# Two-block sequence model with gated, attention, mLSTM and SSD mixers

A Trainium2 kernel in raw Bass, and a series of changes to it. Each change is traced through the code, then its result is given.

The sync engine streams weight pairs into a ring of three `raw` slots. The scalar engine rounds each pair into `whi`, the vector engine puts the remainder in `wlo`, and the tensor engine multiplies both with the split activations into the PSUM slots `pp`. A `Stream` object on each of the last three engines walks the pairs through windows, and the scalar and vector engines evacuate the previous pair after preparing a later one, while mixer work runs in between on the five banks of `pm`. Each block ends in a feed-forward part that repeats two up pairs and one down pair, twice a trip, in a loop of four trips. Semaphores such as `hi_ready`, `lo_ready` and `pair_done` count pairs over the whole run, and named semaphores order the mixers.

## The inputs

The reference program's inputs, by name, type and shape:

~~~text
x: float32 [1, 256, 1024]
norm_mix_pre: float32 [1, 1024]
w_in: float32 [1, 1024, 6672]
gla_w_g2: float32 [1, 16, 256]
gla_b_g: float32 [1, 256]
gla_norm: float32 [1, 128]
pool_w: float32 [1, 4, 128, 128]
pool_scale: float32 [1, 512]
w_branch_a: float32 [1, 512, 1024]
w_branch_b: float32 [1, 512, 1024]
w_branch_c: float32 [1, 512, 1024]
w_out: float32 [1, 1024, 1024]
norm_mix_post: float32 [1, 1024]
norm_ffn_pre: float32 [1, 1024]
ffn_w_gate: float32 [1, 1024, 2816]
ffn_w_up: float32 [1, 1024, 2816]
ffn_w_down: float32 [1, 2816, 1024]
norm_ffn_post: float32 [1, 1024]
norm1_g_2: float32 [1, 1024]
w_in_2: float32 [1, 1024, 13336]
hg_lb_logits_2: float32 [1, 1024]
hg_norm_g_2: float32 [1, 128]
ml_conv_w_2: float32 [1, 4, 1024]
ml_conv_b_2: float32 [1, 1024]
ml_gate_b_2: float32 [1, 8]
ml_norm_g_2: float32 [1, 256]
mb_conv_w_2: float32 [1, 4, 2048]
mb_conv_b_2: float32 [1, 2048]
mb_dt_bias_2: float32 [1, 16]
mb_a_log_2: float32 [1, 16]
mb_d_2: float32 [1, 16]
mb_norm_g_2: float32 [1, 1024]
w_br_hg_2: float32 [1, 1024, 1024]
w_br_ml_2: float32 [1, 1024, 1024]
w_br_mb_2: float32 [1, 1024, 1024]
w_out_2: float32 [1, 1024, 1024]
norm2_g_2: float32 [1, 1024]
w_up_2: float32 [1, 1024, 5632]
ffn_conv_w_2: float32 [1, 3, 5632]
ffn_conv_b_2: float32 [1, 5632]
w_down_2: float32 [1, 2816, 1024]
final_g_2: float32 [1024]
~~~

## The kernel

This version passes the check below. Parts that the changes do not touch are left out, as marked.

~~~python
import concourse.bass as bass
from concourse import mybir
from contextlib import ExitStack
import numpy as np
F32 = mybir.dt.float32
F32R = mybir.dt.float32r
I32 = mybir.dt.int32
ACT = mybir.ActivationFunctionType
ALU = mybir.AluOpType
AX = mybir.AxisListType
T = 256
D = 1024
KT = D // 128
FF = 2816
FT = FF // 128
PW = 2048
EPS = 1e-6
NEG = -1e30
RING = 3
LEVELS = [128, 64, 32, 16, 8, 4, 2, 1]
GQ, GK, GR, GV = 0, 2, 4, 8
MQ, MK, MV = 12, 16, 20
PU, GATE1 = 24, 28
HQ, HFG, HI, HG, HK = 0, 8, 16, 24, 48
LQ, LK, LV, LO = 32, 36, 40, 24
XS, XB, XC, XZ = 0, 8, 12, 16
GATE2 = [32, 40, 32]
SQ = 40
RMS_T, RCP_T = 38, 39
OUT = 0
POOL_TILES = 53
# ... lines 32 to 60 left out
)
N1, N2, NF = len(PAIRS1), len(PAIRS2), FT + FT // 2
FFN1 = N1
BLK2 = N1 + NF
FFN2 = BLK2 + N2
NPAIRS = FFN2 + NF
PAIR = dict(enumerate(PAIRS1)) | {BLK2 + n: s for n, s in enumerate(PAIRS2)}
# ... lines 68 to 71 left out
COLS = {}
# ... lines 73 to 79 left out
NCOLS = _n
CIDENT, CONES, CMASK, CMASKT, CLEVEL = 0, 128, 384, 512, 640
CALIBI, CALCOL, CHEAD, CINV = 640 + 8 * 128, 640 + 8 * 128 + 256, 640 + 8 * 128 + 272, 640 + 8 * 128 + 303
NCONST = CINV + 64
def constants():
    c = np.zeros((128, NCONST), np.float32)
    s, t = np.arange(128)[:, None], np.arange(128)[None, :]
    c[:, CIDENT:CIDENT + 128] = np.eye(128)
    c[:, CONES:CONES + 256] = 1.0
    c[:, CMASK:CMASK + 128] = np.where(s <= t, 0.0, NEG)
# ... lines 90 to 102 left out
def build(nc, stream, xT, cols, consts, g1w, g2w, poolw, ifw, dtw, rows, out, STOP=99):
    ctx = ExitStack()
    with ctx:
        def sb(name, shape, dt=F32):
            return ctx.enter_context(nc.sbuf_tensor(name, shape, dt))
        sems = {}
        def S(name):
            if name not in sems:
                sems[name] = ctx.enter_context(nc.semaphore(name))
            return sems[name]
        raw = sb("raw", [128, RING, PW])
        whi = sb("whi", [128, RING, PW], F32R)
        wlo = sb("wlo", [128, RING, PW], F32R)
        X = sb("X", [128, KT, T])
        HF = sb("HF", [128, KT, T])
        XH = sb("XH", [128, KT, T], F32R)
        XL = sb("XL", [128, KT, T], F32R)
        y_at = nc.sbuf_base
        Y = sb("Y", [128, 32, T], F32R)
        U = nc.alloc_sbuf_tensor_at("U", [128, 16, T], F32, offset=y_at + 16 * T * 4)
        P = sb("P", [128, POOL_TILES, T])
        C = sb("C", [128, NCONST])
        PC = sb("PC", [128, NCOLS])
        G1W = sb("G1W", [128, KT * 16])
        IFW = sb("IFW", [128, KT * 8])
        DTW = sb("DTW", [128, KT * 16])
        RW = sb("RW", [36, 8])
        SC = sb("SC", [128, 128])
        R = sb("R", [36, 7 * T])
        SM = R[0:16, 0:3 * T]
        LR = R[32:36, 0:6 * T].rearrange("p (a t) -> p a t", a=6)
        DR = R[0:16, 3 * T:7 * T].rearrange("p (a t) -> p a t", a=4)
        RMS, RCP = P[:, RMS_T, :], P[:, RCP_T, :]
        G2W, PLW = U[0:16, 4:5, :].rearrange("p a t -> p (a t)"), U[:, 6:8, :].rearrange("p a t -> p (a t)")
        pp = [ctx.enter_context(nc.psum_tensor(f"pp{i}", [128, 512], F32)) for i in range(RING)]
        pm = ctx.enter_context(nc.psum_tensor("pm", [128, 5 * 512], F32))
        arrived = [S(f"weights_arrived{i}") for i in range(RING)]
        hi_ready, lo_ready, pair_done = (S(n) for n in ("hi_ready", "lo_ready", "pair_done"))
        conv_started = S("conv_started")
        ident = C[:, CIDENT:CIDENT + 128]
        ones = C[:, CONES:CONES + 128]
        def col(name, i=0):
            return PC[:, COLS[name] + i:COLS[name] + i + 1]
        block = ctx.enter_context(nc.Block())
        self = dict(locals())
        @block.sync
# ... lines 149 to 166 left out
                sp.wait_ge(lo_ready, p - RING + 1)
                load(p, p % RING)
            sp.wait_ge(S("result_ready"), 8)
            sp.dma_start(out, P[:, 8:16, :]).then_inc(S("result_stored"), 16)
            sp.wait_ge(S("result_stored"), 16)
        parts = {}
        for engine in ("tensor", "scalar", "vector", "gpsimd"):
            parts[engine] = engine
        program(nc, block, S, self, STOP)
def program(nc, block, S, L, STOP):
    raw, whi, wlo, X, HF, XH, XL, Y, P, C, PC = (L[k] for k in "raw whi wlo X HF XH XL Y P C PC".split())
    G1W, IFW, DTW, G2W, PLW, RW, RMS, RCP, SM, SC = (L[k] for k in "G1W IFW DTW G2W PLW RW RMS RCP SM SC".split())
    pp, pm, arrived, hi_ready, lo_ready, pair_done, conv_started = (
        L[k] for k in "pp pm arrived hi_ready lo_ready pair_done conv_started".split())
    ident, ones, col = L["ident"], L["ones"], L["col"]
    def bank(n):
        return pm[:, n * 512:(n + 1) * 512]
    def split_hi(act, p, slot, turn):
        act.wait_ge(arrived[slot], turn * 16 + 16)
        if not isinstance(p, int) or p >= RING:
            act.wait_ge(pair_done, p - (RING - 1))
        act.activation(whi[:, slot, :], raw[:, slot, :], ACT.Copy).then_inc(hi_ready, 1)
    def split_lo(dve, p, slot):
        dve.wait_ge(hi_ready, p + 1)
# ... lines 191 to 228 left out
    def evac_act(act, p, spec):
# ... lines 230 to 233 left out
        if kind == "copy":
            act.activation(P[:, at:at + 2, :], ps[:, :].rearrange("p (a t) -> p a t", a=2), ACT.Copy,
                           scale=arg).then_inc(S("act_taken"), 1)
        elif kind == "tanh":
            act.activation(P[:, at:at + 2, :], ps[:, :].rearrange("p (a t) -> p a t", a=2), ACT.Tanh,
                           scale=arg).then_inc(S("act_taken"), 1)
        elif kind == "copyA":
            act.activation(P[:, at:at + arg + 1:arg, :], ps[:, :].rearrange("p (a t) -> p a t", a=2),
                           ACT.Copy).then_inc(S("act_taken"), 1)
        elif kind == "conv":
            for h in range(2):
# ... lines 245 to 302 left out
    def wait_evac(eng, p):
        found = {}
        for x in PAIR:
            if x <= p:
                who, n = taken(x)
                found[who] = n
        for who, n in found.items():
            eng.wait_ge(S(who), n)
# ... lines 311 to 338 left out
        def go(self, n=1):
            for _ in range(n):
                p = self.p
                if p >= self.stop:
                    return
                if self.who == "pe":
                    if p - RING in PAIR:
                        who, n = taken(p - RING)
                        self.eng.wait_ge(S(who), n)
                    pair_matmuls(self.eng, p, p % RING, PAIR[p][0])
                else:
                    self.ahead(p)
                    if p > self.first:
                        self.evac(p - 1)
                self.p += 1
        def window(self, first, n):
            assert self.p == first, (self.p, first)
            self.first, self.stop = first, first + n
        def finish(self):
            self.go(self.stop - self.p)
            if self.who != "pe":
                self.evac(self.stop - 1)
    def norm_pe(pe, n):
        for k in range(KT):
            if k % 2 == 0:
                pe.wait_ge(S("norm_squares"), 4 * n + k // 2 + 1)
            i = pe.matmul(bank(0)[:, 0:256], ones, P[:, SQ + k, :], start=k == 0, stop=k == KT - 1)
        i.then_inc(S("norm_sums"), 1)
    def norm_act(act, n, src, split):
        for k in range(0, KT, 2):
            act.activation(P[:, SQ + k:SQ + k + 2, :], src[:, k:k + 2, :], ACT.Square).then_inc(S("norm_squares"), 1)
        act.wait_ge(S("norm_sums"), n + 1)
        act.activation(RMS[:, :], bank(0)[:, 0:256], ACT.Sqrt, bias=SC[:, 127:128], scale=1.0 / D).then_inc(S("norm_rms"), 1)
        if split is not None:
            for k in range(0, KT, 2):
                act.wait_ge(S("norm_tiles"), 8 * split + k + 2)
                act.activation(XH[:, k:k + 2, :], HF[:, k:k + 2, :], ACT.Copy).then_inc(S("x_hi"), 1)
    def norm_dve(dve, n, src, gain, split, dst=None, done=None):
        dve.wait_ge(S("norm_rms"), n + 1)
        link(dve, dve.reciprocal(RCP[:, :], RMS[:, :]))
        for k in range(KT):
            if split is not None:
                dve.scalar_tensor_tensor(HF[:, k, :], src[:, k, :], col(gain, k), RCP[:, :], ALU.mult, ALU.mult)\
                   .then_inc(S("norm_tiles"), 1)
            elif done:
                dve.scalar_tensor_tensor(dst[:, k, :], src[:, k, :], col(gain, k), RCP[:, :], ALU.mult, ALU.mult)\
                   .then_inc(S(done), 1)
            else:
                link(dve, dve.scalar_tensor_tensor(src[:, k, :], src[:, k, :], col(gain, k), RCP[:, :], ALU.mult, ALU.mult))
                dve.tensor_tensor(X[:, k, :], X[:, k, :], src[:, k, :], ALU.add).then_inc(S("x_updated"), 1)
        if split is not None:
            lo_parts(dve, 4 * splits[split])
    splits = {0: 0, 1: 2, 2: 3, 3: 5}
    mixes = {1: 1, 2: 4}
    def lo_parts(dve, base, scale=1.0):
        for k in range(0, KT, 2):
            dve.wait_ge(S("x_hi"), base + k // 2 + 1)
            dve.scalar_tensor_tensor(XL[:, k:k + 2, :], HF[:, k:k + 2, :], scale, XH[:, k:k + 2, :].bitcast(F32),
                                     ALU.mult, ALU.subtract).then_inc(S("x_lo"), 1)
    def mix_act(act, b):
        for k in range(0, KT, 2):
            act.wait_ge(S(f"mixed_ready{b}"), k + 2 if b == 1 else k // 2 + 1)
            act.activation(XH[:, k:k + 2, :], HF[:, k:k + 2, :], ACT.Copy, scale=0.5).then_inc(S("x_hi"), 1)
    def x_ready(pe, rewrite):
        pe.wait_ge(S("x_lo"), 4 * rewrite + 4)
    L.update({k: v for k, v in locals().items() if k != "L"})
    mixers(nc, block, S, L, STOP)
def mixers(nc, block, S, L, STOP):
    (X, HF, XH, XL, Y, P, C, PC, G1W, IFW, DTW, G2W, PLW, RW, RMS, RCP, SM, SC, U, LR, DR, pp, pm, bank, ident, ones,
     col, link, Stream, pair_done, conv_started, hi_ready, lo_ready, norm_pe, norm_act, norm_dve, lo_parts,
     mix_act, x_ready, mixes, three_passes, whi, wlo, raw, arrived, split_hi, split_lo) = (
# ... lines 410 to 441 left out
    def gated_pe(pe, r, st):
        g = gated(r)
        if r == 0:
            pe.wait_ge(S("g1_copied"), 1)
            for t in range(2):
                i = pe.matmul(bank(3)[:, t * 256:t * 256 + 256], G2W[:, t * 128:t * 128 + 128], SM[0:16, 0:256], start=True, stop=True)
            i.then_inc(S("logit_ready"), 1)
        for n in range(9):
            if n == 0:
                pe.wait_ge(S("gated_inputs_ready"), r + 1)
            else:
                pe.wait_ge(S("gated_z_ready"), 2 * (8 * r + n))
            if n >= 2 or r:
                pe.wait_ge(S("scores_taken"), 9 * r + n - 1 if n >= 2 else 9 * r)
            if n <= 1 and r:
                pe.wait_ge(S("gated_y_done"), r)
            st.go(1 if n % 2 or r == 0 and n < 6 else 0)
            b0 = 1024 * (n % 2)
            for h in range(4):
                tile, j = divmod(h, g["hp"])
                rows = slice(j * g["dk"], (j + 1) * g["dk"])
                at_h = b0 + score_slot(g, h) * 256
                if n == 1:
                    i = pe.matmul(pm[:, at_h:at_h + 128], g["z"][rows, tile, 0:128],
                                  g["z"][rows, tile, 128:256], start=True, stop=True)
                    continue
                for u in range(2):
                    at = slice(u * 128, u * 128 + 128)
                    lhs, rhs = (g["k"], g["q"]) if n == 0 else (g["z"], g["z"])
                    i = pe.matmul(pm[:, at_h + u * 128:at_h + u * 128 + 128], lhs[rows, tile, at],
                                  rhs[rows, tile, at], start=True, stop=True)
            i.then_inc(S("scores_ready"), 1)
        pe.wait_ge(S("scores_taken"), 9 * r + 9)
        for h in range(4):
            o = pm[:, h * 256:h * 256 + 256]
            pe.matmul(o, g["v"](0, h), a_words(g, h)[:, 0:256], start=True, stop=False)
            i = pe.matmul(o[:, 128:256], g["v"](1, h), a_words(g, h)[:, 256:384], start=False, stop=True)
        i.then_inc(S("gated_o_ready"), 1)
        st.go(1)
        pe.wait_ge(S("gated_squares"), r + 1)
        for h in range(4):
            i = pe.matmul(bank(2)[0:4, 0:256], head_of(4, h), g["z_sq"][:, h, :] if "z_sq" in g else HF[:, 4 + h, :],
                          start=h == 0, stop=h == 3)
        i.then_inc(S("gated_sums"), 1)
        st.go(1)
        pe.wait_ge(S("gated_rsqrt"), r + 1)
        for h in range(4):
            i = pe.matmul(bank(3 + h // 2)[:, (h % 2) * 256:(h % 2) * 256 + 256], row_sel(4, h), SM[0:4, 256:512], start=True, stop=True)
        i.then_inc(S("gated_norm_spread"), 1)
    def gated_act(act, r, st):
        g = gated(r)
        n0 = g["nt"]
        if r == 0:
            act.wait_ge(S("logit_ready"), 1)
            for t in range(2):
                act.activation(HF[:, 2 + t, :], bank(3)[:, t * 256:t * 256 + 256], ACT.Identity, bias=col("gla_b_g", t))\
                   .then_inc(S("gate_logits"), 1)
        else:
            if r == 2:
                act.wait_ge(S("gated_y_done"), 2)
            act.activation(g["z"], g["q"], ACT.Tanh, scale=0.5).then_inc(S("hg_tanh"), 1)
            act.activation(g["k"], g["b"], ACT.Tanh, scale=0.5).then_inc(S("hg_tanh"), 1)
        act.wait_ge(S("gate_abs"), r + 1)
        link(act, act.activation(g["z"], g["z"], ACT.Exp))
        act.activation(g["z"], g["z"], ACT.Ln, bias=one).then_inc(S("gate_log"), 1)
        st.go(1 if r < 2 else 0)
        for n in range(8):
            act.wait_ge(S("gated_diff_ready"), 8 * r + n + 1)
            act.wait_ge(S("scores_ready"), 9 * r + n + 1)
            half = LEVELS[n]
            d, z = blocks(g["d"], half), blocks(g["z"], half)
            act.activation(z[:, :, half:], d[:, :, half:], ACT.Exp, scale=g["scale"]).then_inc(S("gated_exp"), 1)
            act.activation(z[:, :, :half], d[:, :, :half], ACT.Exp, scale=-g["scale"]).then_inc(S("gated_exp"), 1)
            st.go(1 if n % 2 == 0 or r == 0 and n < 5 else 0)
        act.wait_ge(S("gated_exp"), 2 * (8 * r + 8))
        act.activation(GD(g), P[:, g["r"]:g["r"] + 4, :], ACT.Tanh, scale=0.5).then_inc(S("gated_r_tanh"), 1)
        act.wait_ge(S("gated_o_ready"), r + 1)
        act.activation(P[:, g["o"]:g["o"] + 4, :], pm[:, 0:1024].rearrange("p (a t) -> p a t", a=4), ACT.Copy)\
           .then_inc(S("gated_o_copied"), 1)
        act.activation(HF[:, 4:8, :], pm[:, 0:1024].rearrange("p (a t) -> p a t", a=4), ACT.Square)\
           .then_inc(S("gated_squares"), 1)
        st.go(1)
        act.wait_ge(S("gated_sums"), r + 1)
        act.activation(SM[0:4, 0:256], bank(2)[0:4, 0:256], ACT.Sqrt, bias=eps4[0:4], scale=4.0 / 128).then_inc(S("gated_rms"), 1)
        st.go(1)
        act.wait_ge(S("gated_y_ready"), r + 1)
        act.activation(Y[:, g["y"]:g["y"] + 4, :], P[:, g["o"]:g["o"] + 4, :], ACT.Copy).then_inc(S("gated_y_hi"), 1)
    def GD(g):
        return HF[:, 0:4, :]
    def gated_dve(dve, r, st):
# ... lines 532 to 549 left out
        A = gated_a(g).rearrange("p (h j t) -> p h j t", h=4, j=3)
# ... lines 551 to 589 left out
    def moba_pe(pe, st):
# ... lines 591 to 603 left out
        for u in range(2):
            i = pe.matmul(bank(2)[0:8, u * 128:u * 128 + 128], SC[:, 72 + 8 * u:80 + 8 * u], ident, start=True, stop=True)
        i.then_inc(S("moba_max_rows"), 1)
        pe.wait_ge(S("moba_max_copied"), 1)
# ... lines 608 to 638 left out
    def moba_act(act, st):
        st.go(2)
        for h in range(4):
            st.go(1 if h % 2 else 0)
        act.wait_ge(S("moba_max_rows"), 1)
        act.activation(SM[0:8, 0:256], bank(2)[0:8, 0:256], ACT.Copy).then_inc(S("moba_max_copied"), 1)
        for h in range(8):
            w = words(4, (h % 2) * 384, 384)
            act.wait_ge(S("moba_scores_t"), h + 1)
            if h >= 2:
                act.wait_ge(S("moba_o"), h - 1)
            for v in range(2):
                s = bank(h % 2)[:, 0:256] if v == 0 else bank(h % 2)[:, 256:384]
                act.activation(w[:, 0:256] if v == 0 else w[:, 256:384], s, ACT.Exp,
                               bias=C[:, CALCOL + v * 8 + h:CALCOL + v * 8 + h + 1]).then_inc(S("moba_exp"), 1)
            st.go(1)
        act.wait_ge(S("moba_o"), 8)
        for b in range(2):
            act.activation(P[:, 8 + 2 * b:10 + 2 * b, :], bank(3 + b).rearrange("p (a t) -> p a t", a=2), ACT.Copy)\
               .then_inc(S("moba_o_copied"), 1)
        act.wait_ge(S("moba_y"), 1)
        act.activation(Y[:, 16:20, :], P[:, 8:12, :], ACT.Copy).then_inc(S("moba_y_hi"), 1)
        act.wait_ge(S("pool_mm"), 1)
        for g in range(4):
            act.activation(P[:, g, :], pm[:, 1536 + g * 256:1792 + g * 256], ACT.Copy, scale=col("pool_scale", g))\
               .then_inc(S("pool_y"), 1)
        act.wait_ge(S("pool_y"), 4)
        act.activation(Y[:, 4:8, :], P[:, 0:4, :], ACT.Copy).then_inc(S("pool_y_hi"), 1)
    def moba_dve(dve, st):
        for h in range(8):
            dve.wait_ge(S("moba_scores"), h + 1)
            for u in range(2):
                dve.tensor_reduce(SC[:, 72 + 8 * u + h:73 + 8 * u + h], bank(h % 2)[:, u * 128:u * 128 + (u + 1) * 128],
                                  AX.X, ALU.max, negate=True).then_inc(S("moba_max"), 1)
            st.go(1 if h % 2 else 0)
# ... lines 674 to 702 left out
    def rows_pe(pe, st):
        for j in range(2):
            for k in range(KT):
                i = pe.matmul(bank(4)[32:36, j * 256:j * 256 + 256], IFW[:, k * 8 + 4 * j:k * 8 + 4 * j + 4], HF[:, k, :], start=k == 0, stop=k == KT - 1)
        for k in range(KT):
            i = pe.matmul(bank(3)[0:16, 0:256], DTW[:, k * 16:k * 16 + 16], HF[:, k, :], start=k == 0, stop=k == KT - 1)
        i.then_inc(S("rows_projected"), 1)
        st.go(3)
        pe.wait_ge(S("rows_ready"), 1)
        for v in range(2):
            at = slice(v * 128, v * 128 + 128)
            pe.matmul(bank(2)[:, v * 4:v * 4 + 4], LR[:, 2, at], C[32:36, CIDENT + 32:CIDENT + 36], start=True, stop=True)
            pe.matmul(bank(3)[:, v * 16:16 + v * 16], DR[:, 2, at], C[0:16, CIDENT:CIDENT + 16], start=True, stop=True)
            i = pe.matmul(bank(3)[:, 32 + v * 16:48 + v * 16], DR[:, 0, at], C[0:16, CIDENT:CIDENT + 16], start=True, stop=True)
        i.then_inc(S("columns_ready"), 1)
    def rows_act(act, st):
        act.wait_ge(S("rows_projected"), 1)
        act.activation(LR[:, 0, :], bank(4)[32:36, 0:256], ACT.Identity, bias=RW[32:36, 0:1]).then_inc(S("rows_biased"), 1)
        act.activation(LR[:, 1, :], bank(4)[32:36, 256:512], ACT.Identity, bias=RW[32:36, 1:2]).then_inc(S("rows_biased"), 1)
        act.activation(DR[:, 0, :], bank(3)[0:16, 0:256], ACT.Identity, bias=RW[0:16, 2:3]).then_inc(S("rows_biased"), 1)
        act.activation(RW[0:16, 4:5], RW[0:16, 3:4], ACT.Exp).then_inc(S("rows_biased"), 1)
        act.wait_ge(S("rows_abs"), 2)
        link(act, act.activation(LR[:, 4, :], LR[:, 4, :], ACT.Exp))
        link(act, act.activation(DR[:, 3, :], DR[:, 3, :], ACT.Exp))
        act.activation(LR[:, 4, :], LR[:, 4, :], ACT.Ln, bias=one[32:36]).then_inc(S("rows_log"), 1)
        act.activation(DR[:, 3, :], DR[:, 3, :], ACT.Ln, bias=one[0:16]).then_inc(S("rows_log"), 1)
        st.go(2)
        act.wait_ge(S("columns_ready"), 1)
        act.activation(SC[:, 0:8], bank(2)[:, 0:8], ACT.Copy).then_inc(S("columns_copied"), 1)
        act.activation(SC[:, 8:72], bank(3)[:, 0:64], ACT.Copy).then_inc(S("columns_copied"), 1)
        act.activation(LR[:, 5, :], LR[:, 5, :], ACT.Exp, scale=-1.0).then_inc(S("exp_minus_m"), 1)
    def rows_dve(dve, st):
        dve.wait_ge(S("rows_biased"), 4)
        dve.scalar_tensor_tensor(LR[:, 4, :], LR[:, 1, :], -1.0, LR[:, 1, :], ALU.mult, ALU.min).then_inc(S("rows_abs"), 1)
        dve.scalar_tensor_tensor(DR[:, 3, :], DR[:, 0, :], -1.0, DR[:, 0, :], ALU.mult, ALU.min).then_inc(S("rows_abs"), 1)
        st.go(1)
        dve.wait_ge(S("rows_log"), 2)
        link(dve, dve.scalar_tensor_tensor(LR[:, 4, :], LR[:, 1, :], 0.0, LR[:, 4, :], ALU.min, ALU.subtract))
        link(dve, dve.tensor_tensor_scan(LR[:, 1, :], C[32:36, CONES:CONES + 256], LR[:, 4, :], 0.0, ALU.mult, ALU.add))
        link(dve, dve.tensor_tensor(LR[:, 2, :], LR[:, 0, :], LR[:, 1, :], ALU.subtract))
        link(dve, dve.memset(LR[:, 0, :], 0.0))
        link(dve, dve.tensor_tensor_scan(LR[:, 3, :], LR[:, 2, :], LR[:, 0, :], 0.0, ALU.max, ALU.add))
        link(dve, dve.tensor_tensor(LR[:, 5, :], LR[:, 1, :], LR[:, 3, :], ALU.add))
        link(dve, dve.tensor_scalar(LR[:, 3, :], LR[:, 3, :], -1.0, None, ALU.mult))
        link(dve, dve.scalar_tensor_tensor(DR[:, 0, :], DR[:, 0, :], 0.0, DR[:, 3, :], ALU.max, ALU.add))
        link(dve, dve.tensor_scalar(DR[:, 3, :], DR[:, 0, :], RW[0:16, 4:5], -1.0, ALU.mult, ALU.mult))
        link(dve, dve.tensor_tensor_scan(DR[:, 1, :], C[0:16, CONES:CONES + 256], DR[:, 3, :], 0.0, ALU.mult, ALU.add))
        dve.tensor_scalar(DR[:, 2, :], DR[:, 1, :], -1.0, None, ALU.mult).then_inc(S("rows_ready"), 1)
        st.go(1)
    def decay_matmuls(pe, dst, rows, h, src, at=0):
        for v in range(2):
            s = dst[:, 0:256] if v == 0 else dst[:, 256:384]
            pe.matmul(s, row_sel(rows, h, at=at), src[:, v * 128:256], start=True, stop=False)
            i = pe.matmul(s[:, 0:128], ident, C[:, CMASK:CMASK + 128], start=False, stop=True)
        return i
    EW = 16
    def mlstm_pe(pe, st):
        for h in range(5):
            if h < 4:
                if h == 0:
                    pe.wait_ge(S("lm_silu"), 2)
                    pe.wait_ge(S("columns_copied"), 2)
                else:
                    pe.wait_ge(S("lm_w"), 2 * h)
                q, k = P[:, LQ + h, :], P[:, LK + h, :]
                pe.matmul(bank(0)[:, 0:256], k[:, 0:128], q, start=True, stop=True)
                pe.matmul(bank(0)[:, 256:384], k[:, 128:256], q[:, 128:256], start=True, stop=True)
                decay_matmuls(pe, bank(1), 4, h, LR[:, 3, :], 32).then_inc(S("lm_scores"), 1)
                st.go(1)
            if h:
                n = h - 1
# ... lines 774 to 796 left out
    def mlstm_act(act, st):
# ... lines 798 to 801 left out
        for h in range(4):
# ... lines 803 to 807 left out
            for v in range(2):
                at = slice(0, 256) if v == 0 else slice(256, 384)
                act.activation(e[:, at], bank(1)[:, at], ACT.Exp, bias=SC[:, v * 4 + h:v * 4 + h + 1]).then_inc(S("lm_exp"), 1)
            st.go(1)
            act.wait_ge(S("lm_h"), h + 1)
# ... lines 813 to 816 left out
            o = bank(3 + h % 2).rearrange("p (a t) -> p a t", a=2)
            act.activation(HF[:, 2 * h:2 * h + 2, :], o, ACT.Copy).then_inc(S("lm_h_copied"), 1)
            act.activation(P[:, EW + 6:EW + 8, :], o, ACT.Square).then_inc(S("lm_h_copied"), 1)
        act.wait_ge(S("lm_ms"), 1)
        act.activation(LR[:, 1, :], LR[:, 1, :], ACT.Sqrt, bias=eps4[32:36], scale=4.0 / 256).then_inc(S("lm_rms"), 1)
        st.go(1)
        for b in range(2):
            act.wait_ge(S("lm_y"), b + 1)
            act.activation(Y[:, 16 + 4 * b:20 + 4 * b, :], HF[:, 4 * b:4 * b + 4, :], ACT.Copy).then_inc(S("lm_y_hi"), 1)
    def mlstm_dve(dve, st):
        for b in range(2):
# ... lines 828 to 866 left out
    TMP, CB, MW = 24, 48, 8
    def cb_words(g):
        return words(CB, g * 384, 384) if g < 3 else words(MW, 1536, 384)
    def ssd_pe(pe, st):
# ... lines 871 to 886 left out
        for h in range(17):
            if h < 16:
                if h >= 2:
                    pe.wait_ge(S("mb_exp"), 2 * (h - 1))
                decay_matmuls(pe, bank(h % 2), 16, h, DR[:, 1, :]).then_inc(S("mb_decay"), 1)
                st.go(1)
            if h:
# ... lines 894 to 911 left out
    def ssd_act(act, st):
# ... lines 913 to 919 left out
        for g in range(4):
            act.wait_ge(S("mb_bc"), g + 1)
            act.activation(cb_words(g), bank(g % 2)[:, 0:384], ACT.Copy, scale=0.25).then_inc(S("mb_cb"), 1)
        act.wait_ge(S("mb_silu"), 6)
        for n in range(4):
            v, q = divmod(n, 2)
            act.wait_ge(S("mb_xtp"), n + 1)
            act.activation(words(TMP, v * 1024 + q * 512, 512), bank(2 + n % 2), ACT.Copy).then_inc(S("mb_xt"), 1)
        for h in range(16):
            e = words(MW, (h % 2) * 384, 384)
# ... lines 930 to 932 left out
            for v in range(2):
                at = slice(0, 256) if v == 0 else slice(256, 384)
                act.activation(e[:, at], bank(h % 2)[:, at], ACT.Exp, bias=SC[:, 8 + v * 16 + h:9 + v * 16 + h]).then_inc(S("mb_exp"), 1)
            st.go(1)
        for b in range(2):
# ... lines 938 to 943 left out
        for b in range(2):
            act.wait_ge(S("mb_yn"), b + 1)
            act.activation(Y[:, 4 * b:4 * b + 4, :], P[:, XS + 4 * b:XS + 4 * b + 4, :], ACT.Copy).then_inc(S("mb_y_hi"), 1)
    def ssd_dve(dve, st):
        for n, at in enumerate((XB, XS, XZ)):
# ... lines 949 to 952 left out
        for h in range(17):
            if h < 16:
# ... lines 955 to 959 left out
                for v in range(2):
                    at = slice(0, 256) if v == 0 else slice(256, 384)
                    dve.wait_ge(S("mb_exp"), 2 * h + v + 1)
                    dve.scalar_tensor_tensor(w[:, at], e[:, at], SC[:, 40 + v * 16 + h:41 + v * 16 + h],
                                             cb_words(h // 4)[:, at], ALU.mult, ALU.mult).then_inc(S("mb_w"), 1)
                st.go(1)
# ... lines 966 to 993 left out
def feed_forward(nc, block, S, L, STOP):
    (X, HF, XH, XL, Y, P, C, PC, SM, SC, pp, pm, bank, col, link, Stream, pair_done, hi_ready, lo_ready, norm_pe,
     norm_act, norm_dve, lo_parts, mix_act, x_ready, mixes, three_passes, whi, wlo, raw, split_hi, split_lo,
     wait_evac) = (
        L[k] for k in ("X HF XH XL Y P C PC SM SC pp pm bank col link Stream pair_done hi_ready lo_ready norm_pe "
                       "norm_act norm_dve lo_parts mix_act x_ready mixes three_passes whi wlo raw split_hi split_lo "
                       "wait_evac").split())
    moba_pe, moba_act, moba_dve, pool_pe, gated_pe, gated_act, gated_dve = (
        L[k] for k in "moba_pe moba_act moba_dve pool_pe gated_pe gated_act gated_dve".split())
    rows_pe, rows_act, rows_dve, mlstm_pe, mlstm_act, mlstm_dve, ssd_pe, ssd_act, ssd_dve = (
        L[k] for k in "rows_pe rows_act rows_dve mlstm_pe mlstm_act mlstm_dve ssd_pe ssd_act ssd_dve".split())
    G1W = L["G1W"]
    F0 = [FFN1, FFN2]
    def up_pe(pe, b, p, slot, g):
        pe.wait_ge(lo_ready, p + 1)
        if not (isinstance(g, int) and g < 2):
            pe.wait_ge(S("up_taken" if b else "up_product"), g - 1)
        for half in range(2):
            for k in range(KT):
                at = k * 256 + half * 128
                done = three_passes(pe, pp[slot][:, half * 256:half * 256 + 256], [u[:, slot, at:at + 128] for u in (whi, wlo)],
                                    [u[:, k, :] for u in (XH, XL)], k == 0, k == KT - 1)
        done.then_inc(pair_done, 1)
    def down_pe(pe, b, p, slot, j, parity):
        pe.wait_ge(lo_ready, p + 1)
        pe.wait_ge(S("hidden_ready"), 2 * j + (FT * b + 2))
        first = isinstance(j, int) and j == 0
        last = isinstance(j, int) and j == FT // 2 - 1
        for kk in range(2):
            y = [Y[:, 4 * part + 2 * parity + kk, :] for part in range(2)]
# ... lines 1024 to 1053 left out
    def act_turn(act, b, p, slot, turn, prev):
        if prev is not None:
            g, ps_slot, par = prev
            n = g + (FT * b + 1)
            th, pr, cg, cu = temps(par % 2)
            gate, value = pp[ps_slot][:, 0:256], pp[ps_slot][:, 256:512]
            act.wait_ge(pair_done, p)
            if b == 0:
                act.activation(th, gate, ACT.Tanh, scale=0.5).then_inc(S("up_tanh"), 1)
            else:
                act.activation(cg, gate, ACT.Identity, bias=fcol("ffn_conv_b", g), scale=fcol("ffn_conv_w", g + 88)).then_inc(S("up_conv"), 1)
                act.activation(cu, value, ACT.Identity, bias=fcol("ffn_conv_b", g + 22), scale=fcol("ffn_conv_w", g + 110)).then_inc(S("up_conv"), 1)
        if turn is not None:
            split_hi(act, p + 2, slot, turn)
        if prev is not None:
            if b:
                act.wait_ge(S("up_taken"), g + 1)
                act.activation(th, cg, ACT.Tanh, scale=0.5).then_inc(S("up_tanh"), 1)
            act.wait_ge(S("up_product"), n)
            act.activation(Y[:, par, :], pr, ACT.Copy).then_inc(S("hidden_hi"), 1)
    def dve_turn(dve, b, p, slot, turn, prev):
        if prev is not None:
            g, ps_slot, par = prev
            n = g + (FT * b + 1)
            th, pr, cg, cu = temps(par % 2)
            gate, value = pp[ps_slot][:, 0:256], pp[ps_slot][:, 256:512]
            if b == 0:
                dve.wait_ge(S("up_tanh"), n)
                dve.scalar_tensor_tensor(pr, th, 1.0, gate, ALU.add, ALU.mult).then_inc(S("up_gated"), 1)
                dve.wait_ge(S("up_gated"), n)
                dve.scalar_tensor_tensor(pr, pr, 0.5, value, ALU.mult, ALU.mult).then_inc(S("up_product"), 1)
            else:
                dve.wait_ge(S("up_conv"), 2 * g + 2)
                for k in (1, 0):
                    lag = 2 - k
                    for c, src, off in ((cg, gate, 0), (cu, value, 22)):
                        i = dve.scalar_tensor_tensor(c[:, lag:], src[:, 0:256 - lag], fcol("ffn_conv_w", g + (44 * k + off)),
                                                     c[:, lag:], ALU.mult, ALU.add)
                        if k == 0 and off:
                            i.then_inc(S("up_taken"), 1)
                            dve.wait_ge(S("up_taken"), g + 1)
                        else:
                            i.then_inc(S("up_taps"), 1)
                            dve.wait_ge(S("up_taps"), 3 * g + (1 + (0 if k else 2) + (1 if off else 0)))
        if turn is not None:
            split_lo(dve, p + 2, slot)
        if prev is not None:
            if b:
                dve.wait_ge(S("up_tanh"), n)
                dve.scalar_tensor_tensor(pr, th, 1.0, cg, ALU.add, ALU.mult).then_inc(S("up_gated"), 1)
                dve.wait_ge(S("up_gated"), n)
                dve.scalar_tensor_tensor(pr, pr, 0.5, cu, ALU.mult, ALU.mult).then_inc(S("up_product"), 1)
            dve.wait_ge(S("hidden_hi"), n)
            dve.tensor_tensor(Y[:, 4 + par, :], pr, Y[:, par, :].bitcast(F32), ALU.subtract).then_inc(S("hidden_ready"), 1)
    def ffn_side(eng, b, turn_fn):
        f = F0[b]
        def turn(p, n, g=None):
            at = f + n + 2
            loaded = at // RING if isinstance(p, int) else None
            prev = None if g is None else (g, (f + n - 1) % RING, g % 4)
            turn_fn(eng, b, p, at % RING, loaded if at < NPAIRS else None, prev)
        turn(f, 0)
        turn(f + 1, 1, 0)
        turn(f + 2, 2, 1)
        turn(f + 3, 3, 2)
        turn(f + 4, 4)
        with eng.Fori(0, 4) as i:
            for j, g in enumerate((3, 4, None, 5, 6, None)):
                n = 5 + j
                at = f + n + 2
                prev = None if g is None else (i * 4 + g, (f + n - 1) % RING, g % 4)
                turn_fn(eng, b, i * 6 + (f + n), at % RING, i * 2 + at // RING, prev)
        turn(f + 29, 29, 19)
        turn(f + 30, 30, 20)
        turn(f + 31, 31)
        turn(f + 32, 32, 21)
# ... lines 1130 to 1132 left out
    def _(pe):
# ... lines 1134 to 1136 left out
        pe.wait_ge(S("norm_tiles"), 8)
        for w in ("G1W", "G2W", "PLW", "IFW", "DTW"):
            pe.wait_ge(S(f"loaded_{w}"), 16)
        for k in range(KT):
            i = pe.matmul(bank(4)[0:16, 0:256], G1W[:, k * 16:k * 16 + 16], HF[:, k, :], start=k == 0, stop=k == KT - 1)
        i.then_inc(S("g1_ready"), 1)
        x_ready(pe, 0)
        st.window(0, 6)
        st.finish()
        if STOP == 0:
            return
        st.window(6, 6)
        wait_evac(pe, 5)
        gated_pe(pe, 0, st)
        st.finish()
        if STOP == 1:
            return
        st.window(12, 14)
        wait_evac(pe, 11)
        moba_pe(pe, st)
        pool_pe(pe, st)
        st.finish()
        if STOP == 2:
            return
        st.window(26, 6)
        pe.wait_ge(S("gated_y_done"), 1)
        pe.wait_ge(S("y1_ready"), 2)
        st.finish()
        x_ready(pe, 1)
        st.window(32, 4)
        st.finish()
        norm_pe(pe, 1)
        norm_pe(pe, 2)
        x_ready(pe, 2)
        if STOP == 3:
            return
        ffn_pe(pe, 0)
        norm_pe(pe, 3)
        norm_pe(pe, 4)
# ... lines 1176 to 1180 left out
        rows_pe(pe, st)
        st.finish()
        if STOP == 5:
            return
        st.window(BLK2 + 12, 12)
        wait_evac(pe, BLK2 + 11)
        gated_pe(pe, 1, st)
        gated_pe(pe, 2, st)
        st.finish()
        if STOP == 6:
            return
        st.window(BLK2 + 24, 16)
        wait_evac(pe, BLK2 + 23)
        mlstm_pe(pe, st)
        st.finish()
        if STOP == 7:
            return
        st.window(BLK2 + 40, 20)
        wait_evac(pe, BLK2 + 39)
        pe.wait_ge(S("gated_y_done"), 3)
        pe.wait_ge(S("lm_y_done"), 2)
        ssd_pe(pe, st)
        st.finish()
        if STOP == 8:
            return
        st.window(BLK2 + 60, 4)
        pe.wait_ge(S("mb_y_done"), 2)
        st.finish()
        x_ready(pe, 4)
        st.window(BLK2 + 64, 4)
        st.finish()
        norm_pe(pe, 5)
        x_ready(pe, 5)
        if STOP == 9:
            return
        ffn_pe(pe, 1)
        norm_pe(pe, 6)
    @block.scalar
    def _(act):
        st = Stream(act, "act")
        act.wait_ge(S("x_loaded"), 16)
        act.wait_ge(S("cols_loaded"), 16)
        act.wait_ge(S("scalars_set"), 4)
        norm_act(act, 0, X, 0)
        st.start()
        act.wait_ge(S("g1_ready"), 1)
        act.activation(SM[0:16, 0:256], bank(4)[0:16, 0:256], ACT.Copy).then_inc(S("g1_copied"), 1)
        st.window(0, 6)
        st.finish()
        if STOP == 0:
            return
        st.window(6, 6)
        wait_evac(act, 5)
        gated_act(act, 0, st)
        st.finish()
        if STOP == 1:
            return
        st.window(12, 14)
        wait_evac(act, 11)
        moba_act(act, st)
        st.finish()
        if STOP == 2:
            return
        st.window(26, 6)
        st.finish()
        mix_act(act, 1)
        st.window(32, 4)
        st.finish()
        wait_evac(act, 35)
        norm_act(act, 1, P[:, OUT:OUT + 8, :], None)
        act.wait_ge(S("x_updated"), 8)
        norm_act(act, 2, X, 1)
        if STOP == 3:
            return
        ffn_side(act, 0, act_turn)
        act.wait_ge(pair_done, BLK2)
        for q in range(4):
            act.activation(P[:, OUT + 2 * q:OUT + 2 * q + 2, :], acc(q), ACT.Copy).then_inc(S("ffn_out"), 1)
        act.wait_ge(S("ffn_out"), 4)
        norm_act(act, 3, P[:, OUT:OUT + 8, :], None)
        act.wait_ge(S("x_updated"), 16)
        norm_act(act, 4, X, 2)
        if STOP == 4:
# ... lines 1264 to 1280 left out
        st.finish()
        if STOP == 7:
            return
        st.window(BLK2 + 40, 20)
        wait_evac(act, BLK2 + 39)
        ssd_act(act, st)
        st.finish()
        if STOP == 8:
            return
        st.window(BLK2 + 60, 4)
        st.finish()
        mix_act(act, 2)
        st.window(BLK2 + 64, 4)
        st.finish()
        wait_evac(act, BLK2 + 67)
        norm_act(act, 5, X, 3)
        if STOP == 9:
            return
        ffn_side(act, 1, act_turn)
        act.wait_ge(S("x_final"), 4)
        norm_act(act, 6, X, None)
    @block.vector
    def _(dve):
        st = Stream(dve, "dve")
        for n, v in ((127, EPS), (126, 4 * EPS), (125, 1.0), (124, 16 * EPS)):
            dve.memset(SC[:, n:n + 1], v).then_inc(S("scalars_set"), 1)
        dve.wait_ge(S("consts_loaded"), 16)
        dve.wait_ge(S("cols_loaded"), 16)
# ... lines 1309 to 1318 left out
        st.finish()
        if STOP == 1:
            return
        st.window(12, 14)
        wait_evac(dve, 11)
        moba_dve(dve, st)
        st.finish()
        if STOP == 2:
            return
        st.window(26, 6)
        wait_evac(dve, 25)
        st.finish()
        lo_parts(dve, 4 * mixes[1], 0.5)
        st.window(32, 4)
        st.finish()
        norm_dve(dve, 1, P[:, OUT:OUT + 8, :], "norm_mix_post", None)
        norm_dve(dve, 2, X, "norm_ffn_pre", 1)
        if STOP == 3:
            return
        ffn_side(dve, 0, dve_turn)
        norm_dve(dve, 3, P[:, OUT:OUT + 8, :], "norm_ffn_post", None)
        norm_dve(dve, 4, X, "norm1_g", 2)
        if STOP == 4:
            return
        st.p = BLK2
        st.window(BLK2, 12)
        dve.wait_ge(S("loaded_RW"), 16)
        rows_dve(dve, st)
        st.finish()
        if STOP == 5:
            return
        st.window(BLK2 + 12, 12)
        wait_evac(dve, BLK2 + 11)
        gated_dve(dve, 1, st)
        gated_dve(dve, 2, st)
        st.finish()
        if STOP == 6:
            return
        st.window(BLK2 + 24, 16)
        wait_evac(dve, BLK2 + 23)
        mlstm_dve(dve, st)
        st.finish()
        if STOP == 7:
            return
        st.window(BLK2 + 40, 20)
        wait_evac(dve, BLK2 + 39)
        ssd_dve(dve, st)
        st.finish()
        if STOP == 8:
            return
        st.window(BLK2 + 60, 4)
        st.finish()
        lo_parts(dve, 4 * mixes[2], 0.5)
        st.window(BLK2 + 64, 4)
        st.finish()
        norm_dve(dve, 5, X, "norm2_g", 3)
        if STOP == 9:
            return
        ffn_side(dve, 1, dve_turn)
        dve.wait_ge(pair_done, NPAIRS)
        for q in range(4):
            dve.tensor_tensor(X[:, 2 * q:2 * q + 2, :], X[:, 2 * q:2 * q + 2, :], acc(q), ALU.add).then_inc(S("x_final"), 1)
        norm_dve(dve, 6, X, "final_g", None, P[:, 8:16, :], "result_ready")
def pair_columns(w, cols):
    return w[:, cols].reshape(KT, 128, 256).transpose(1, 0, 2).reshape(128, PW)
def weight_stream(i):
    s = np.empty((NPAIRS, 128, PW), np.float32)
# ... lines 1386 to 1440 left out
def kernel(**inputs):
# ... lines 1442 to 1463 left out
    aps = [nc.dram_tensor(k, a.shape, F32, kind="ExternalInput").ap() for k, a in arrays.items()]
    out = nc.dram_tensor("out", (128, KT, T), F32, kind="ExternalOutput").ap()
# ... lines 1466 to 1469 left out
~~~

## The check

Each version is built for the chip and then run in the instruction-level simulator with its race detector on. The run must end, and the outputs must be finite and agree with the reference within bounds. A version can fail by a data race (a PSUM bank conflict among them), a semaphore race, a deadlock, NaN or inf, wrong values, a read of memory that it has not written, or a refusal by the build. The simulator fills memory that was never written with NaN and refuses most reads of bytes that still belong to an earlier tile.

## Change 1, to the kernel above

~~~diff
--- before.py
+++ after.py
@@ -136,6 +136,7 @@
         G2W, PLW = U[0:16, 4:5, :].rearrange("p a t -> p (a t)"), U[:, 6:8, :].rearrange("p a t -> p (a t)")
         pp = [ctx.enter_context(nc.psum_tensor(f"pp{i}", [128, 512], F32)) for i in range(RING)]
         pm = ctx.enter_context(nc.psum_tensor("pm", [128, 5 * 512], F32))
+        print("sbuf left", nc.sbuf_bytes_remaining)
         arrived = [S(f"weights_arrived{i}") for i in range(RING)]
         hi_ready, lo_ready, pair_done = (S(n) for n in ("hi_ready", "lo_ready", "pair_done"))
         conv_started = S("conv_started")
@@ -173,6 +174,7 @@
         for engine in ("tensor", "scalar", "vector", "gpsimd"):
             parts[engine] = engine
         program(nc, block, S, self, STOP)
+        print("sems", len(sems))
 def program(nc, block, S, L, STOP):
     raw, whi, wlo, X, HF, XH, XL, Y, P, C, PC = (L[k] for k in "raw whi wlo X HF XH XL Y P C PC".split())
     G1W, IFW, DTW, G2W, PLW, RW, RMS, RCP, SM, SC = (L[k] for k in "G1W IFW DTW G2W PLW RW RMS RCP SM SC".split())
@@ -712,8 +714,8 @@
         for v in range(2):
             at = slice(v * 128, v * 128 + 128)
             pe.matmul(bank(2)[:, v * 4:v * 4 + 4], LR[:, 2, at], C[32:36, CIDENT + 32:CIDENT + 36], start=True, stop=True)
-            pe.matmul(bank(3)[:, v * 16:16 + v * 16], DR[:, 2, at], C[0:16, CIDENT:CIDENT + 16], start=True, stop=True)
-            i = pe.matmul(bank(3)[:, 32 + v * 16:48 + v * 16], DR[:, 0, at], C[0:16, CIDENT:CIDENT + 16], start=True, stop=True)
+            pe.matmul(bank(2)[:, 8 + v * 16:24 + v * 16], DR[:, 2, at], C[0:16, CIDENT:CIDENT + 16], start=True, stop=True)
+            i = pe.matmul(bank(2)[:, 40 + v * 16:56 + v * 16], DR[:, 0, at], C[0:16, CIDENT:CIDENT + 16], start=True, stop=True)
         i.then_inc(S("columns_ready"), 1)
     def rows_act(act, st):
         act.wait_ge(S("rows_projected"), 1)
@@ -728,8 +730,7 @@
         act.activation(DR[:, 3, :], DR[:, 3, :], ACT.Ln, bias=one[0:16]).then_inc(S("rows_log"), 1)
         st.go(2)
         act.wait_ge(S("columns_ready"), 1)
-        act.activation(SC[:, 0:8], bank(2)[:, 0:8], ACT.Copy).then_inc(S("columns_copied"), 1)
-        act.activation(SC[:, 8:72], bank(3)[:, 0:64], ACT.Copy).then_inc(S("columns_copied"), 1)
+        act.activation(SC[:, 0:72], bank(2)[:, 0:72], ACT.Copy).then_inc(S("columns_copied"), 1)
         act.activation(LR[:, 5, :], LR[:, 5, :], ACT.Exp, scale=-1.0).then_inc(S("exp_minus_m"), 1)
     def rows_dve(dve, st):
         dve.wait_ge(S("rows_biased"), 4)
@@ -761,7 +762,7 @@
             if h < 4:
                 if h == 0:
                     pe.wait_ge(S("lm_silu"), 2)
-                    pe.wait_ge(S("columns_copied"), 2)
+                    pe.wait_ge(S("columns_copied"), 1)
                 else:
                     pe.wait_ge(S("lm_w"), 2 * h)
                 q, k = P[:, LQ + h, :], P[:, LK + h, :]
@@ -1007,7 +1008,7 @@
     def up_pe(pe, b, p, slot, g):
         pe.wait_ge(lo_ready, p + 1)
         if not (isinstance(g, int) and g < 2):
-            pe.wait_ge(S("up_taken" if b else "up_product"), g - 1)
+            pe.wait_ge(S("up_taken"), g + (FT * b - 1))
         for half in range(2):
             for k in range(KT):
                 at = k * 256 + half * 128
@@ -1067,7 +1068,7 @@
             split_hi(act, p + 2, slot, turn)
         if prev is not None:
             if b:
-                act.wait_ge(S("up_taken"), g + 1)
+                act.wait_ge(S("up_taken"), n)
                 act.activation(th, cg, ACT.Tanh, scale=0.5).then_inc(S("up_tanh"), 1)
             act.wait_ge(S("up_product"), n)
             act.activation(Y[:, par, :], pr, ACT.Copy).then_inc(S("hidden_hi"), 1)
@@ -1082,6 +1083,8 @@
                 dve.scalar_tensor_tensor(pr, th, 1.0, gate, ALU.add, ALU.mult).then_inc(S("up_gated"), 1)
                 dve.wait_ge(S("up_gated"), n)
                 dve.scalar_tensor_tensor(pr, pr, 0.5, value, ALU.mult, ALU.mult).then_inc(S("up_product"), 1)
+                dve.wait_ge(S("up_product"), n)
+                dve.engine_nop().then_inc(S("up_taken"), 1)
             else:
                 dve.wait_ge(S("up_conv"), 2 * g + 2)
                 for k in (1, 0):
@@ -1091,7 +1094,7 @@
                                                      c[:, lag:], ALU.mult, ALU.add)
                         if k == 0 and off:
                             i.then_inc(S("up_taken"), 1)
-                            dve.wait_ge(S("up_taken"), g + 1)
+                            dve.wait_ge(S("up_taken"), n)
                         else:
                             i.then_inc(S("up_taps"), 1)
                             dve.wait_ge(S("up_taps"), 3 * g + (1 + (0 if k else 2) + (1 if off else 0)))
@@ -1158,12 +1161,11 @@
         st.finish()
         if STOP == 2:
             return
-        st.window(26, 6)
+        st.window(26, 10)
         pe.wait_ge(S("gated_y_done"), 1)
         pe.wait_ge(S("y1_ready"), 2)
-        st.finish()
+        st.go(6)
         x_ready(pe, 1)
-        st.window(32, 4)
         st.finish()
         norm_pe(pe, 1)
         norm_pe(pe, 2)
@@ -1287,10 +1289,9 @@
         st.finish()
         if STOP == 8:
             return
-        st.window(BLK2 + 60, 4)
-        st.finish()
+        st.window(BLK2 + 60, 8)
+        st.go(4)
         mix_act(act, 2)
-        st.window(BLK2 + 64, 4)
         st.finish()
         wait_evac(act, BLK2 + 67)
         norm_act(act, 5, X, 3)
@@ -1325,11 +1326,10 @@
         st.finish()
         if STOP == 2:
             return
-        st.window(26, 6)
+        st.window(26, 10)
         wait_evac(dve, 25)
-        st.finish()
+        st.go(7)
         lo_parts(dve, 4 * mixes[1], 0.5)
-        st.window(32, 4)
         st.finish()
         norm_dve(dve, 1, P[:, OUT:OUT + 8, :], "norm_mix_post", None)
         norm_dve(dve, 2, X, "norm_ffn_pre", 1)
@@ -1366,10 +1366,9 @@
         st.finish()
         if STOP == 8:
             return
-        st.window(BLK2 + 60, 4)
-        st.finish()
+        st.window(BLK2 + 60, 8)
+        st.go(5)
         lo_parts(dve, 4 * mixes[2], 0.5)
-        st.window(BLK2 + 64, 4)
         st.finish()
         norm_dve(dve, 5, X, "norm2_g", 3)
         if STOP == 9:
~~~

The change gathers the column matmuls in bank(2) under one copy, counts up_taken across both feed-forward blocks, and merges Stream windows around x_ready, mix_act and lo_parts. Two things are to be checked: whether every up_taken count that up_pe awaits is reached, and whether every hi_ready count awaited in the vector engine's st.go(7) and st.go(5) can arrive before the evacuations that mix_act awaits.

In `dve_turn`, block 0 runs g from 0 to 21 and adds one to up_taken per g through `dve.engine_nop().then_inc(S("up_taken"), 1)`; block 1 adds one per g on its last tap. After group g the count is g + 1 in block 0 and g + 23 in block 1. up_pe asks for g - 1 and g + 21, which group g - 2 leaves, so every count is reached.

`go` calls `self.ahead(p)` before `self.evac(p - 1)`. Splits run two pairs ahead, as `split_lo(dve, p + 2, slot)` shows where it takes over at pair 36. The scalar engine's `st.window(26, 6)` ends with pair 33 split and hi_ready at 34; `mix_act(act, 1)` then waits for mixed_ready1 up to 8. In `st.go(7)` at p = 32 the vector engine needs hi_ready at 35 for pair 34, and evac(31), which completes mixed_ready1, stands behind that wait. Neither engine moves.

`st.go(5)` has the same circle, and `rows_pe` drives bank(2) from two row tiles, a collision by the Trainium skill's PSUM page. Both come later in program order.

Verdict: it deadlocks.

Result: the version deadlocked.

~~~text
DeadlockException: Deadlock detected!
simulate(): machine quiescent with 6 timeline(s) still parked — deadlock:
  Core 0: DVE waits for ACT, ACT waits for DVE.
  The program has branches, so an instruction said to be still to come may never run.
  Core 0: DVE is stuck at I-9502 (EventSemaphore, just before kernel.py:195): hi_ready (Sem103) is 34 and must be >= 35. ACT I-8056 (Activation, kernel.py:190) would add 1, but comes 2 instructions after I-8053, where ACT is stuck; 99 more instructions would add to it.
  Core 0: ACT is stuck at I-8053 (Activation, kernel.py:403): mixed_ready1 (Sem199) is 6 and must be >= 8. DVE I-9507 (TensorTensor, kernel.py:296) would add 1, but comes 3 instructions after I-9502, where DVE is stuck; 1 more instruction would add to it.
[cut]
~~~

## Change 2, to the kernel above

~~~diff
--- before.py
+++ after.py
@@ -136,6 +136,7 @@
         G2W, PLW = U[0:16, 4:5, :].rearrange("p a t -> p (a t)"), U[:, 6:8, :].rearrange("p a t -> p (a t)")
         pp = [ctx.enter_context(nc.psum_tensor(f"pp{i}", [128, 512], F32)) for i in range(RING)]
         pm = ctx.enter_context(nc.psum_tensor("pm", [128, 5 * 512], F32))
+        print("sbuf left", nc.sbuf_bytes_remaining)
         arrived = [S(f"weights_arrived{i}") for i in range(RING)]
         hi_ready, lo_ready, pair_done = (S(n) for n in ("hi_ready", "lo_ready", "pair_done"))
         conv_started = S("conv_started")
@@ -173,6 +174,7 @@
         for engine in ("tensor", "scalar", "vector", "gpsimd"):
             parts[engine] = engine
         program(nc, block, S, self, STOP)
+        print("sems", len(sems))
 def program(nc, block, S, L, STOP):
     raw, whi, wlo, X, HF, XH, XL, Y, P, C, PC = (L[k] for k in "raw whi wlo X HF XH XL Y P C PC".split())
     G1W, IFW, DTW, G2W, PLW, RW, RMS, RCP, SM, SC = (L[k] for k in "G1W IFW DTW G2W PLW RW RMS RCP SM SC".split())
@@ -1007,7 +1009,7 @@
     def up_pe(pe, b, p, slot, g):
         pe.wait_ge(lo_ready, p + 1)
         if not (isinstance(g, int) and g < 2):
-            pe.wait_ge(S("up_taken" if b else "up_product"), g - 1)
+            pe.wait_ge(S("up_taken"), g + (FT * b - 1))
         for half in range(2):
             for k in range(KT):
                 at = k * 256 + half * 128
@@ -1067,7 +1069,7 @@
             split_hi(act, p + 2, slot, turn)
         if prev is not None:
             if b:
-                act.wait_ge(S("up_taken"), g + 1)
+                act.wait_ge(S("up_taken"), n)
                 act.activation(th, cg, ACT.Tanh, scale=0.5).then_inc(S("up_tanh"), 1)
             act.wait_ge(S("up_product"), n)
             act.activation(Y[:, par, :], pr, ACT.Copy).then_inc(S("hidden_hi"), 1)
@@ -1082,6 +1084,8 @@
                 dve.scalar_tensor_tensor(pr, th, 1.0, gate, ALU.add, ALU.mult).then_inc(S("up_gated"), 1)
                 dve.wait_ge(S("up_gated"), n)
                 dve.scalar_tensor_tensor(pr, pr, 0.5, value, ALU.mult, ALU.mult).then_inc(S("up_product"), 1)
+                dve.wait_ge(S("up_product"), n)
+                dve.engine_nop().then_inc(S("up_taken"), 1)
             else:
                 dve.wait_ge(S("up_conv"), 2 * g + 2)
                 for k in (1, 0):
@@ -1091,7 +1095,7 @@
                                                      c[:, lag:], ALU.mult, ALU.add)
                         if k == 0 and off:
                             i.then_inc(S("up_taken"), 1)
-                            dve.wait_ge(S("up_taken"), g + 1)
+                            dve.wait_ge(S("up_taken"), n)
                         else:
                             i.then_inc(S("up_taps"), 1)
                             dve.wait_ge(S("up_taps"), 3 * g + (1 + (0 if k else 2) + (1 if off else 0)))
@@ -1325,11 +1329,10 @@
         st.finish()
         if STOP == 2:
             return
-        st.window(26, 6)
+        st.window(26, 10)
         wait_evac(dve, 25)
-        st.finish()
+        st.go(7)
         lo_parts(dve, 4 * mixes[1], 0.5)
-        st.window(32, 4)
         st.finish()
         norm_dve(dve, 1, P[:, OUT:OUT + 8, :], "norm_mix_post", None)
         norm_dve(dve, 2, X, "norm_ffn_pre", 1)
@@ -1366,10 +1369,9 @@
         st.finish()
         if STOP == 8:
             return
-        st.window(BLK2 + 60, 4)
-        st.finish()
+        st.window(BLK2 + 60, 8)
+        st.go(5)
         lo_parts(dve, 4 * mixes[2], 0.5)
-        st.window(BLK2 + 64, 4)
         st.finish()
         norm_dve(dve, 5, X, "norm2_g", 3)
         if STOP == 9:
~~~

The change counts up_taken across both feed-forward blocks, adding an engine_nop increment in the first, and merges the vector engine's windows around lo_parts. Two things are to be checked: whether every hi_ready count awaited in st.go(7) and st.go(5) can arrive before the vector engine issues the evacuations that mix_act awaits, and whether up_taken reaches each awaited count only after its pp slot has been read.

`go` calls `self.ahead(p)` and only then `self.evac(p - 1)`. The streams split two pairs ahead: `split_hi(act, p + 2, slot, turn)` and `split_lo(dve, p + 2, slot)` continue that lead at pair 36. The scalar engine keeps `st.window(26, 6)` and `st.finish()`, which split up to pair 33 and leave hi_ready at 34. Pair 34 belongs to its next window, behind `mix_act(act, 1)`, whose waits on mixed_ready1 are 2, 4, 6 and 8.

The vector engine's `st.go(7)` evacuates pairs 26 to 30, and at p = 32 first prepares pair 34, where `dve.wait_ge(hi_ready, p + 1)` needs 35. evac(31), which brings mixed_ready1 to 8, comes after it. The scalar engine waits for that evacuation and the vector engine for that split, so both stop. `st.go(5)` would repeat this with BLK2 + 67 against BLK2 + 66, later in the program.

In block 0 the `engine_nop` follows a wait for up_product at n, and block 1 counts its last tap. The totals g + 1 and g + 23 follow the pp reads, so up_taken holds.

Verdict: it deadlocks.

Result: the version deadlocked.

~~~text
DeadlockException: Deadlock detected!
simulate(): machine quiescent with 6 timeline(s) still parked — deadlock:
  Core 0: DVE waits for ACT, ACT waits for DVE.
  The program has branches, so an instruction said to be still to come may never run.
  Core 0: DVE is stuck at I-9503 (EventSemaphore, just before kernel.py:195): hi_ready (Sem103) is 34 and must be >= 35. ACT I-8056 (Activation, kernel.py:190) would add 1, but comes 2 instructions after I-8053, where ACT is stuck; 99 more instructions would add to it.
  Core 0: ACT is stuck at I-8053 (Activation, kernel.py:403): mixed_ready1 (Sem199) is 6 and must be >= 8. DVE I-9508 (TensorTensor, kernel.py:296) would add 1, but comes 3 instructions after I-9503, where DVE is stuck; 1 more instruction would add to it.
[cut]
~~~

## Change 3, to the kernel above

~~~diff
--- before.py
+++ after.py
@@ -136,6 +136,7 @@
         G2W, PLW = U[0:16, 4:5, :].rearrange("p a t -> p (a t)"), U[:, 6:8, :].rearrange("p a t -> p (a t)")
         pp = [ctx.enter_context(nc.psum_tensor(f"pp{i}", [128, 512], F32)) for i in range(RING)]
         pm = ctx.enter_context(nc.psum_tensor("pm", [128, 5 * 512], F32))
+        print("sbuf left", nc.sbuf_bytes_remaining)
         arrived = [S(f"weights_arrived{i}") for i in range(RING)]
         hi_ready, lo_ready, pair_done = (S(n) for n in ("hi_ready", "lo_ready", "pair_done"))
         conv_started = S("conv_started")
@@ -173,6 +174,7 @@
         for engine in ("tensor", "scalar", "vector", "gpsimd"):
             parts[engine] = engine
         program(nc, block, S, self, STOP)
+        print("sems", len(sems))
 def program(nc, block, S, L, STOP):
     raw, whi, wlo, X, HF, XH, XL, Y, P, C, PC = (L[k] for k in "raw whi wlo X HF XH XL Y P C PC".split())
     G1W, IFW, DTW, G2W, PLW, RW, RMS, RCP, SM, SC = (L[k] for k in "G1W IFW DTW G2W PLW RW RMS RCP SM SC".split())
@@ -712,8 +714,8 @@
         for v in range(2):
             at = slice(v * 128, v * 128 + 128)
             pe.matmul(bank(2)[:, v * 4:v * 4 + 4], LR[:, 2, at], C[32:36, CIDENT + 32:CIDENT + 36], start=True, stop=True)
-            pe.matmul(bank(3)[:, v * 16:16 + v * 16], DR[:, 2, at], C[0:16, CIDENT:CIDENT + 16], start=True, stop=True)
-            i = pe.matmul(bank(3)[:, 32 + v * 16:48 + v * 16], DR[:, 0, at], C[0:16, CIDENT:CIDENT + 16], start=True, stop=True)
+            pe.matmul(bank(2)[:, 8 + v * 16:24 + v * 16], DR[:, 2, at], C[0:16, CIDENT:CIDENT + 16], start=True, stop=True)
+            i = pe.matmul(bank(2)[:, 40 + v * 16:56 + v * 16], DR[:, 0, at], C[0:16, CIDENT:CIDENT + 16], start=True, stop=True)
         i.then_inc(S("columns_ready"), 1)
     def rows_act(act, st):
         act.wait_ge(S("rows_projected"), 1)
@@ -728,8 +730,7 @@
         act.activation(DR[:, 3, :], DR[:, 3, :], ACT.Ln, bias=one[0:16]).then_inc(S("rows_log"), 1)
         st.go(2)
         act.wait_ge(S("columns_ready"), 1)
-        act.activation(SC[:, 0:8], bank(2)[:, 0:8], ACT.Copy).then_inc(S("columns_copied"), 1)
-        act.activation(SC[:, 8:72], bank(3)[:, 0:64], ACT.Copy).then_inc(S("columns_copied"), 1)
+        act.activation(SC[:, 0:72], bank(2)[:, 0:72], ACT.Copy).then_inc(S("columns_copied"), 1)
         act.activation(LR[:, 5, :], LR[:, 5, :], ACT.Exp, scale=-1.0).then_inc(S("exp_minus_m"), 1)
     def rows_dve(dve, st):
         dve.wait_ge(S("rows_biased"), 4)
@@ -761,7 +762,7 @@
             if h < 4:
                 if h == 0:
                     pe.wait_ge(S("lm_silu"), 2)
-                    pe.wait_ge(S("columns_copied"), 2)
+                    pe.wait_ge(S("columns_copied"), 1)
                 else:
                     pe.wait_ge(S("lm_w"), 2 * h)
                 q, k = P[:, LQ + h, :], P[:, LK + h, :]
@@ -1007,7 +1008,7 @@
     def up_pe(pe, b, p, slot, g):
         pe.wait_ge(lo_ready, p + 1)
         if not (isinstance(g, int) and g < 2):
-            pe.wait_ge(S("up_taken" if b else "up_product"), g - 1)
+            pe.wait_ge(S("up_taken"), g + (FT * b - 1))
         for half in range(2):
             for k in range(KT):
                 at = k * 256 + half * 128
@@ -1067,7 +1068,7 @@
             split_hi(act, p + 2, slot, turn)
         if prev is not None:
             if b:
-                act.wait_ge(S("up_taken"), g + 1)
+                act.wait_ge(S("up_taken"), n)
                 act.activation(th, cg, ACT.Tanh, scale=0.5).then_inc(S("up_tanh"), 1)
             act.wait_ge(S("up_product"), n)
             act.activation(Y[:, par, :], pr, ACT.Copy).then_inc(S("hidden_hi"), 1)
@@ -1082,6 +1083,8 @@
                 dve.scalar_tensor_tensor(pr, th, 1.0, gate, ALU.add, ALU.mult).then_inc(S("up_gated"), 1)
                 dve.wait_ge(S("up_gated"), n)
                 dve.scalar_tensor_tensor(pr, pr, 0.5, value, ALU.mult, ALU.mult).then_inc(S("up_product"), 1)
+                dve.wait_ge(S("up_product"), n)
+                dve.engine_nop().then_inc(S("up_taken"), 1)
             else:
                 dve.wait_ge(S("up_conv"), 2 * g + 2)
                 for k in (1, 0):
@@ -1091,7 +1094,7 @@
                                                      c[:, lag:], ALU.mult, ALU.add)
                         if k == 0 and off:
                             i.then_inc(S("up_taken"), 1)
-                            dve.wait_ge(S("up_taken"), g + 1)
+                            dve.wait_ge(S("up_taken"), n)
                         else:
                             i.then_inc(S("up_taps"), 1)
                             dve.wait_ge(S("up_taps"), 3 * g + (1 + (0 if k else 2) + (1 if off else 0)))
~~~

The change gathers the column matmuls in bank(2) under one copy to SC, and counts up_taken across both feed-forward blocks with an added engine_nop increment in the first. Two things are to be checked: whether up_taken reaches each count awaited by up_pe, act_turn and dve_turn only after the reads it covers, and whether one columns_copied increment covers every column of SC[:, 0:72] in its former place.

In block 0, `dve_turn` waits for up_tanh, reads gate and then value, and waits for up_product at n before `dve.engine_nop().then_inc(S("up_taken"), 1)`. The 22 groups leave 22. Block 1 counts on its last tap, behind the waits on up_conv and up_taps, so group g makes g + 23, which is n. up_pe asks for the count of group g - 2, from g = 3 on the former owner of its slot; at g = 2 that owner is the last pair before the feed-forward part, evacuated before it starts. This place holds.

The copy takes bank(2) columns 0 to 7, 8 to 39 and 40 to 71, each in its former SC column, and its single increment meets the wait for 1. The writes into that bank decide. `LR = R[32:36, 0:6 * T]` puts the first matmul on the row tile at partition 32, and `DR = R[0:16, 3 * T:7 * T]` puts the next on the tile at 0. Both outputs span 128 partitions of bank(2), and rows_ready is awaited only before the loop.

The Trainium skill's page "PSUM — Partial Sum Buffer" states that two row tiles of one tiling mode writing one bank and quadrant together collide, with an error from 4 columns on. These write 4 and 16, unordered: a race on the chip too.

Verdict: it fails with a data race.

Result: the version failed with a data race.

~~~text
PsumBankConflict: PSUM bank conflict (core 0): PE WRITE(pm) and the earlier PE WRITE(pm) both use PSUM bank 5, partitions 0-31, and nothing orders them: the earlier instruction is PE instruction #3757 and engine PE is only synchronized with PE instructions through #3612. PSUM collision: two Tensor Engine matmuls from different row tiles (stationary operands at SBUF partitions 32 and 0, tiling mode 32x128) write the same PSUM bank quadrant (partitions 0-127 and 0-127) without ordering. The PE array runs different row tiles of one tiling mode concurrently; on trn2 this is NRT error 1004 (PSUM_COLLISION) at 4 or more fp32 columns per matmul and silently wrong sums at 1-2 columns. Order the two with a semaphore wait, or put them on different banks. (neuron-cc's scheduler fences such pairs, in a pass concourse does not run; Tile serializes the accesses to each PSUM bank.)
[cut]
~~~
